# A change to a kernel

A Trainium2 kernel in Tile. Each change is traced through the code before it is run; then its result is given, and at the end why.

## The inputs

From the reference program:

~~~python
D_MODEL = 1024
BATCH = 1
SEQ = 256
DEPTH = 2
DEC_BATCH = 1
DEC_SEQ = 32
PAST_LEN = 512
CHUNK = 64
N_META = 16
H_RET = 4
DK_RET = D_MODEL // 8
DV_RET = 2 * DK_RET
H_SB = 8
D_SB = D_MODEL // 8
Q_BLOCK = 128
POOL_WINDOWS = (2, 4, 8, 16)
N_POOL_GROUPS = 4
D_POOL = D_MODEL
DG_POOL = D_POOL // N_POOL_GROUPS
POOL_BUF = max(POOL_WINDOWS) - 1
N_BRANCH = 3
D_BRANCH = D_MODEL
D_FF = ((8 * D_MODEL // 3 + 127) // 128) * 128
ROPE_BASE = 10000.0
LN_EPS = 1e-5
ALPHA = (2 * DEPTH) ** 0.25
BETA = (8 * DEPTH) ** -0.25
IN_SPLITS = (H_RET * DK_RET, H_RET * DK_RET, H_RET * DV_RET, H_RET * DV_RET,
             H_SB * D_SB, H_SB * D_SB, H_SB * D_SB, D_POOL, N_BRANCH * D_MODEL)
D_IN = sum(IN_SPLITS)
kernel_name = 'hybrid_retention_stickbreak_pool_stream'
_drawn_inputs = setup_inputs
def setup_inputs(seed: int = 0) -> dict:
    key = jax.random.key(seed)
    ks = jax.random.split(key, 20)
    f32 = jnp.float32
    nrm = lambda k, shape: jax.random.normal(k, shape, f32)
    return {
        'x_prompt': nrm(ks[0], (BATCH, SEQ, D_MODEL)),
        'x_sample': nrm(ks[1], (DEC_BATCH, DEC_SEQ, D_MODEL)),
        'cache_sb_k': nrm(ks[2], (DEPTH, DEC_BATCH, PAST_LEN, H_SB, D_SB)),
        'cache_sb_v': nrm(ks[3], (DEPTH, DEC_BATCH, PAST_LEN, H_SB, D_SB)),
        'state_ret': 0.5 * nrm(ks[4], (DEPTH, DEC_BATCH, H_RET, DK_RET, DV_RET)),
        'state_pool': nrm(ks[5], (DEPTH, DEC_BATCH, POOL_BUF, D_POOL)),
        'meta_tokens': nrm(ks[6], (N_META, D_MODEL)),
        'w_in': nrm(ks[7], (DEPTH, D_MODEL, D_IN)) * D_MODEL ** -0.5,
        'ret_norm_g': 1.0 + 0.1 * nrm(ks[8], (DEPTH, H_RET, DV_RET)),
        'pool_mix_w': nrm(ks[9], (DEPTH, N_POOL_GROUPS, DG_POOL, DG_POOL)) * DG_POOL ** -0.5,
        'pool_scale': 1.0 + 0.1 * nrm(ks[10], (DEPTH, D_POOL)),
        'w_branch': nrm(ks[11], (DEPTH, N_BRANCH, D_BRANCH, D_MODEL)) * (D_BRANCH ** -0.5 * BETA),
        'w_out': nrm(ks[12], (DEPTH, D_MODEL, D_MODEL)) * (D_MODEL ** -0.5 * BETA),
        'ffn1_up': nrm(ks[13], (DEPTH, D_MODEL, 2 * D_FF)) * D_MODEL ** -0.5,
        'ffn1_down': nrm(ks[14], (DEPTH, D_FF, D_MODEL)) * (D_FF ** -0.5 * BETA),
        'ffn2_up': nrm(ks[15], (DEPTH, D_MODEL, 2 * D_FF)) * D_MODEL ** -0.5,
        'ffn2_down': nrm(ks[16], (DEPTH, D_FF, D_MODEL)) * (D_FF ** -0.5 * BETA),
        'ln_g': 1.0 + 0.1 * nrm(ks[17], (DEPTH, 3, D_MODEL)),
        'ln_b': 0.02 * nrm(ks[18], (DEPTH, 3, D_MODEL)),
    }
def setup_inputs(seed=0):
    import zlib
    import numpy as np
    out = dict(_drawn_inputs(seed))
    spreads = {}
    factors = {'cache_sb_k': 7.931,
     'cache_sb_v': 3.026,
     'state_pool': 3.698,
     'ret_norm_g': 6.93,
     'pool_scale': 4.793}
    for name, (base, spread) in spreads.items():
        noise = np.random.default_rng([zlib.crc32(name.encode()), seed]).standard_normal(out[name].shape)
        drawn = base * np.exp(spread * noise) if base else spread * noise
        out[name] = jnp.asarray(drawn.astype(out[name].dtype))
    for name, factor in factors.items():
        out[name] = (out[name] * factor).astype(out[name].dtype)
    return out
~~~

## The kernel

This version passes the check below. Parts that the changes do not touch are left out, as marked.

~~~python
import math
from contextlib import ExitStack
import numpy as np
import concourse.bass as bass
import concourse.tile as tile
from concourse import mybir
from concourse._compat import with_exitstack
F32 = mybir.dt.float32
F32R = mybir.dt.float32r
AF = mybir.ActivationFunctionType
ALU = mybir.AluOpType
D = 1024
KD = 8
SEQ = 256
DEPTH = 2
SMP = 32
PAST = 512
META = 16
MP = META + SEQ
T = MP + SMP
HR = 4
DV = 256
HS = 8
POOLB = 15
DFF = 2816
KF = DFF // 128
EPS = 1e-5
ALPHA = (2 * DEPTH) ** 0.25
EPS_S = EPS / (ALPHA * ALPHA)
SCALE = 128.0 ** -0.5
TW = T + 2
UCHUNKS = 16
TPD = 8
NRAW = 5
AHEAD = 3
TPB = 8
NT_T = 16
LN_SET, SIG_SET = "natural_log_exp_and_others", "sigmoid_and_others"
NT_W = 7
def weight_tiles(l):
    out = []
    def chunk(name, pre, ks, n):
        for k in ks:
            out.append((name, pre, k, n))
    for j in range(KF):
        chunk("ffn1_up", (l,), range(KD), j)
        chunk("ffn1_up", (l,), range(KD), KF + j)
    for n in range(KD):
        chunk("ffn1_down", (l,), range(KF), n)
    for g in range(2):
        for base in (32, 40, 24):
            for i in range(4):
                chunk("w_in", (l,), range(KD), base + 4 * g + i)
    for n in range(24):
        chunk("w_in", (l,), range(KD), n)
    for n in range(KD):
        chunk("w_in", (l,), range(KD), 64 + n)
        chunk("w_branch", (l, 1), range(KD), n)
    for n in POOL_ORDER:
        chunk("w_in", (l,), range(KD), 48 + n)
    for n in range(KD):
        chunk("w_in", (l,), range(KD), 56 + n)
        chunk("w_branch", (l, 0), range(KD), n)
    for g in POOL_GROUPS:
        for n in range(2):
            chunk("pool_mix_w", (l, g), range(2), n)
    for n in range(KD):
        chunk("w_in", (l,), range(KD), 72 + n)
        chunk("w_branch", (l, 2), range(KD), n)
    for n in range(KD):
        chunk("w_out", (l,), range(KD), n)
    for j in range(KF):
        chunk("ffn2_up", (l,), range(KD), j)
        chunk("ffn2_up", (l,), range(KD), KF + j)
    for n in range(KD):
        chunk("ffn2_down", (l,), range(KF), n)
    return out
POOL_GROUPS = (3, 2, 1, 0)
POOL_ORDER = tuple(2 * g + i for g in POOL_GROUPS for i in range(2))
def tables():
    t = {}
    t["ident"] = np.eye(128, dtype=np.float32)
    t["ones"] = np.full((128, 128), 1.0 / 1024, np.float32)
    i = np.arange(128)
    low = (i[None, :] < i[:, None]).astype(np.float32)
    t["low"] = low
    d1 = np.zeros((128, 416), np.float32)
    d1[:, 16:144] = 1 - low
    d1[:, 288:416] = 1 - low
    t["d1p"] = d1
    r = np.arange(128) % 32
    c = np.arange(32)
    vn = (c[None, :] < r[:, None]).astype(np.float32)
    cm = np.arange(16)
    vm = ((cm[None, :] < r[:, None]) & (r[:, None] < 16)).astype(np.float32)
    vis = np.concatenate([vn, vm], 1)
    t["vis"] = vis
    d1s = np.zeros((128, 560), np.float32)
    d1s[:, 512:] = 1 - vis
    t["d1s"] = d1s
    half = 64
    inv = np.float32(10000.0) ** (-np.arange(half, dtype=np.float32) / np.float32(half))
    pos = np.concatenate([np.arange(MP), META + PAST + np.arange(SMP)]).astype(np.float32)
    ang = (inv[:, None].astype(np.float32) * pos[None, :]).astype(np.float32)
    cos = np.cos(ang).astype(np.float32)
    sin = np.sin(ang).astype(np.float32)
    cos2 = np.concatenate([cos, cos], 0)
# ... lines 108 to 119 left out
        same = (np.arange(48)[None, :] < 16) == (np.arange(48)[:, None] < 16)
# ... lines 121 to 132 left out
    t["eps"] = np.stack([np.full(128, EPS_S), np.full(128, EPS)], 1).astype(np.float32)
    return t, [float(np.exp(lg[h] * 32.0)) for h in range(HR)]
TABLES, GAMMA32 = tables()
TAB_OFF = {}
# ... lines 137 to 140 left out
TAB_W = _o
VEC_RG, VEC_PS = 96, 112
VEC_W = 128
@with_exitstack
def trunk(ctx, tc, xT, wts, kc_d, vc_d, s0_d, sp_d, vec_d, tab_d, y_d, kv_d, ret_d, pool_d):
    nc = tc.nc
    PSUM = bass.MemoryType.PSUM
    const = ctx.enter_context(tc.tile_pool(name="const", bufs=1))
    quad = ctx.enter_context(tc.tile_pool(name="quad", bufs=21))
    wraw = ctx.enter_context(tc.tile_pool(name="wraw", bufs=NRAW))
    whl = ctx.enter_context(tc.tile_pool(name="whl", bufs=4))
    tmp = ctx.enter_context(tc.tile_pool(name="tmp", bufs=2))
    psd = ctx.enter_context(tc.tile_pool(name="psd", bufs=3, space=PSUM))
    psa = ctx.enter_context(tc.tile_pool(name="psa", bufs=5, space=PSUM))
    V, A, G, PE, SP = nc.vector, nc.scalar, nc.gpsimd, nc.tensor, nc.sync
    def newquad(name, dt=F32):
        return quad.tile([128, 4, TW], dt, tag="q", name=name)
    def pair(name):
        return [newquad(f"{name}{i}") for i in range(2)]
    def pair_r(name):
        return ([newquad(f"{name}h{i}", F32R) for i in range(2)],
                [newquad(f"{name}l{i}", F32R) for i in range(2)])
    def t304(name, dt=F32):
        return tmp.tile([128, T], dt, tag="t", name=name, bufs=NT_T)
    def t560(name, dt=F32):
        return tmp.tile([128, 560], dt, tag="w", name=name, bufs=NT_W)
    def pa():
        return psa.tile([128, 512], F32, tag="a", name="pa")
    def tt(e, out, a, b, op):
        e.tensor_tensor(out=out, in0=a, in1=b, op=op)
    def stt(e, out, a, s, b, op0, op1):
        e.scalar_tensor_tensor(out=out, in0=a, scalar=s, in1=b, op0=op0, op1=op1)
    def act(out, in_, f=AF.Copy, **kw):
        A.activation(out, in_, f, **kw)
    tab = const.tile([128, TAB_W], F32, name="tab")
    vec = const.tile([128, VEC_W], F32, name="vec")
    onesr = const.tile([128, 2, 128], F32R, name="onesr")
    def TB(k):
        o, s = TAB_OFF[k]
        ap = tab[:, o:o + int(np.prod(s))]
        if len(s) == 2:
            ap = ap.rearrange("p (a b) -> p a b", a=s[0])
        return ap
    ident = TB("ident")
    ntiles = wts.shape[0] * TPD
    raws, his, los = {}, {}, {}
    state = {"raw": 0, "blk": 0, "pos": 0}
    def fetch(i):
        if i < wts.shape[0]:
            raws[i] = wraw.tile([128, TPD * 128], F32, tag="raw", name="raw")
            SP.dma_start(out=raws[i], in_=wts[i])
    def prep_hi(b):
        if b * TPB < ntiles:
            hi = whl.tile([128, TPB * 128], F32R, tag="hi", name="whi", bufs=AHEAD + 2)
            act(hi, raws[b])
            his[b] = hi
    def prep_lo(b):
        if b * TPB < ntiles:
            lo = whl.tile([128, TPB * 128], F32R, tag="lo", name="wlo", bufs=AHEAD + 1)
            tt(V, lo, raws[b], his[b].bitcast(F32), ALU.subtract)
            los[b] = lo
            raws.pop(b)
            fetch(b + NRAW)
    def begin(h, hl):
        A.preload_act_table_set(SIG_SET)
        raws[0] = wraw.tile([128, TPD * 128], F32, tag="raw", name="raw")
        parts = ((0, 2), (2, 4), (4, 8))
        for a, b in parts:
            q = slice(a % 4, a % 4 + b - a)
            SP.dma_start(out=raws[0][:, a * 128:b * 128], in_=wts[0, :, a * 128:b * 128])
            SP.dma_start(out=h[a // 4][:, q, 0:T], in_=xT[a // 4, :, q])
        for i in range(1, NRAW):
            fetch(i)
        hi = whl.tile([128, TPB * 128], F32R, tag="hi", name="whi", bufs=AHEAD + 2)
        lo = whl.tile([128, TPB * 128], F32R, tag="lo", name="wlo", bufs=AHEAD + 1)
        for a, b in parts:
            p = slice(a * 128, b * 128)
            act(hi[:, p], raws[0][:, p])
            tt(V, lo[:, p], raws[0][:, p], hi[:, p].bitcast(F32), ALU.subtract)
            for n in range(a, b):
                split(hl[0][n // 4][:, n % 4, 0:T], hl[1][n // 4][:, n % 4, 0:T], h[n // 4][:, n % 4, 0:T])
        his[0], los[0] = hi, lo
        raws.pop(0)
        fetch(NRAW)
        prep_hi(1)
        state["blk"] = 1
    def wtile():
        p = state["pos"]
        state["pos"] += 1
        b = p // TPB
        while state["blk"] <= b + AHEAD:
            prep_hi(state["blk"] + 1)
            prep_lo(state["blk"])
            state["blk"] += 1
        his.pop(b - 1, None)
        los.pop(b - 1, None)
        hi, lo = his[b], los[b]
        o = (p % TPB) * 128
        return hi[:, o:o + 128], lo[:, o:o + 128]
    side = []
    def pump(n=2):
        for g in list(side[:n]):
            try:
                next(g)
            except StopIteration:
                side.remove(g)
    def drain():
        while side:
            pump(2)
    later = []
    def defer(n, fn):
        later.append([n, fn])
    def flush_later():
        for e in list(later):
            later.remove(e)
            e[1]()
    def tick():
        for e in list(later):
            e[0] -= 1
            if e[0] <= 0:
                later.remove(e)
                e[1]()
    stages = []
    def start(gen):
        try:
            next(gen)
            stages.append(gen)
        except StopIteration:
            pass
    def advance():
        for g in list(stages):
            try:
                next(g)
            except StopIteration:
                stages.remove(g)
    def settle():
        while stages:
            advance()
    def dense(xs, c0, c1=T, pool=None, nside=2):
        pump(nside)
        tick()
        ps = pa() if pool == "a" else psd.tile([128, 512], F32, tag="d", name="pd")
        n = len(xs)
        o = ps[:, c0:c1]
        for k, (xh, xl) in enumerate(xs):
            wh, wl = wtile()
            PE.matmul(o, wh, xh[:, c0:c1], start=(k == 0), stop=False)
            PE.matmul(o, wh, xl[:, c0:c1], start=False, stop=False)
            PE.matmul(o, wl, xh[:, c0:c1], start=False, stop=(k == n - 1))
        advance()
        return ps
    def hl_list(hl, n):
        return [(hl[0][k // 4][:, k % 4], hl[1][k // 4][:, k % 4]) for k in range(n)]
    def split(hi, lo, src, e=None):
        act(hi, src)
        tt(e or V, lo, src, hi.bitcast(F32), ALU.subtract)
    def rstd0(y, var, eps_i):
        act(y, var, AF.Ln, bias=TB("eps")[:, eps_i:eps_i + 1])
        act(y, y, AF.Exp, scale=-0.5)
    def rstd1(y, t, var, eps_i):
        tt(V, t, y, y, ALU.mult)
        stt(V, t, var, (EPS_S, EPS)[eps_i], t, ALU.add, ALU.mult)
        V.tensor_scalar(out=t, in0=t, scalar1=-0.5, scalar2=1.5, op0=ALU.mult, op1=ALU.add)
        tt(V, y, y, t, ALU.mult)
    def copy_to(dst, x, b):
        if b is None:
            act(dst, x)
        else:
            act(dst, x, AF.Identity, bias=b)
    def sigmoid_to(dst, x, b):
        if b is None:
            act(dst, x, AF.Sigmoid)
        else:
            act(dst, x, AF.Sigmoid, bias=b)
    def mul_to(dst, x, b, y):
        if b is None:
            tt(V, dst, y, x, ALU.mult)
        else:
            stt(V, dst, x, b, y, ALU.add, ALU.mult)
    def split_t(x):
        n = x.shape[-1]
        hi, lo = t304("st_hi", F32R)[:, 0:n], t304("st_lo", F32R)[:, 0:n]
        split(hi, lo, x)
        return hi, lo
    def mean(i, parts, c):
        p = pa()
        PE.matmul(p[:, c], onesr[:, i], parts[0], start=True, stop=False)
        PE.matmul(p[:, c], onesr[:, i], parts[1], start=False, stop=True)
        return p
    class Norm:
        def __init__(self, h, c0, gi, final=False):
            self.h, self.c0, self.gi, self.final = h, c0, gi, final
            self.c = slice(c0, T)
            self.gb = vec[:, gi * 16:gi * 16 + 16].rearrange("p (n t) -> p n t", t=2)
            self.s, self.q, self.ready = t304("lns"), t304("lnq"), False
            A.preload_act_table_set(LN_SET)
            self.pending, self.used = [], 0
            if not final:
                self.un = pair_r("un")
                for i in range(2):
                    gb = self.gb[:, 4 * i:4 * i + 4]
                    hi, lo = self.un[0][i][:, :, T:TW], self.un[1][i][:, :, T:TW]
                    act(hi, gb)
                    tt(V, lo, gb, hi.bitcast(F32), ALU.subtract)
        def r(self, n):
            return self.h[n // 4][:, n % 4, self.c]
        def chunk(self, n, ps, scale):
            c, r = self.c, self.r(n)
            stt(V, r, ps[:, c], scale, r, ALU.mult, ALU.add)
            if n == 1:
                self.s0 = t304("ln0", F32R)
                tt(G, self.s0[:, c], self.r(0), r, ALU.add)
            elif n == 2:
                p = pa()
                PE.matmul(p[:, c], onesr[:, 0], self.s0[:, c], start=True, stop=True)
                self.piv = t304("lnp")
                act(self.piv[:, c], p[:, c])
            elif n == 3:
                for i in range(4, KD):
                    tt(G, self.r(i), self.r(i), self.piv[:, c], ALU.subtract)
            for i in {3: (0, 1), 4: (2, 3, 4)}.get(n, (n,) if n > 4 else ()):
                start(self.centre(i))
        def centre(self, n):
            c, r = self.c, self.r(n)
            e = V if n >= 6 else G
            if n < 4:
                tt(V, r, r, self.piv[:, c], ALU.subtract)
            if not self.final:
                hi, lo, g = self.un[0][n // 4][:, n % 4, c], self.un[1][n // 4][:, n % 4, c], self.gb[:, n, 0:1]
                act(hi, r, AF.Copy, scale=g)
            sq = t304("sq") if n else self.q
            act(sq[:, c], r, AF.Square)
            if self.final and n == KD - 1:
                self.sq = sq
                return
            if n == 1:
                tt(e, self.s[:, c], self.r(0), r, ALU.add)
# ... lines 378 to 380 left out
            if not self.final:
                stt(V, lo, r, g, hi.bitcast(F32), ALU.mult, ALU.subtract)
            if n:
                tt(e, self.q[:, c], self.q[:, c], sq[:, c], ALU.add)
        def stats(self, p1, p2):
            c = self.c
            self.nm, self.var, self.rs, self.rt = t304("lnn"), t304("lnv"), t304("rs_y"), t304("rs_t")
            nm, v = self.nm[:, c], self.var[:, c]
            act(v, p1[:, c], AF.Square)
            V.tensor_scalar(out=nm, in0=p1[:, c], scalar1=-1.0, scalar2=None, op0=ALU.mult)
            tt(V, v, p2[:, c], v, ALU.subtract)
            rstd0(self.rs[:, c], v, 0)
            if not self.final:
                A.preload_act_table_set(SIG_SET)
        def newton(self):
            c = self.c
            rstd1(self.rs[:, c], self.rt[:, c], self.var[:, c], 0)
        def run(self):
            c = self.c
            parts = [split_t(x[:, c]) for x in (self.s, self.q)]
            yield
            self.stats(*[mean(1, p, c) for p in parts])
            yield
            self.newton()
            self.ready = True
            self.hl = pair_r("hn")
            yield
            yield
            for n in range(KD + 2):
                if n < KD:
                    self.scale(n)
                if 1 <= n <= KD:
                    r, gb = self.r(n - 1), self.gb[:, n - 1]
                    act(r, r, AF.Identity, scale=gb[:, 0:1], bias=gb[:, 1:2])
                    act(self.hl[0][(n - 1) // 4][:, (n - 1) % 4, self.c], r)
                if n >= 2:
                    i, j = (n - 2) // 4, (n - 2) % 4
                    hi, lo = self.hl[0][i][:, j, self.c], self.hl[1][i][:, j, self.c]
                    tt(V, lo, self.r(n - 2), hi.bitcast(F32), ALU.subtract)
                yield
        def scale(self, n):
            r = self.r(n)
            tt(G, r, r, self.nm[:, self.c], ALU.add)
            tt(G, r, r, self.rs[:, self.c], ALU.mult)
        def finish(self):
            c = self.c
            p1, p2 = pa(), pa()
            one = TB("ones")
            PE.matmul(p1[:, c], one, self.s[:, c], start=True, stop=False)
            PE.matmul(p2[:, c], one, self.q[:, c], start=True, stop=False)
            PE.matmul(p1[:, c], one, self.r(KD - 1), start=False, stop=True)
            PE.matmul(p2[:, c], one, self.sq[:, c], start=False, stop=True)
            self.stats(p1, p2)
            for n in range(KD):
                tt(G if n in (2, 5) else V, self.r(n), self.r(n), self.nm[:, c], ALU.add)
            self.newton()
            for n in range(KD):
                r, gb = self.r(n), self.gb[:, n]
                tt(G if n in (3, 5) else V, r, r, self.rs[:, c], ALU.mult)
                if n in (1, 6, 7):
                    V.tensor_scalar(out=r, in0=r, scalar1=gb[:, 0:1], scalar2=gb[:, 1:2], op0=ALU.mult, op1=ALU.add)
                else:
                    act(r, r, AF.Identity, scale=gb[:, 0:1], bias=gb[:, 1:2])
                if n % 2:
                    m = n % 4 - 1
                    SP.dma_start(out=y_d[n // 4, :, m:m + 2], in_=self.h[n // 4][:, m:m + 2, META:T])
        def value(self, ps, c0):
            c = slice(c0, T)
            cc = tmp.tile([128, 2], F32, tag="cc", name="cc", bufs=7)
            V.tensor_copy(cc, ps[:, T:TW])
            t = t304("un")
            stt(V, t[:, c], self.nm[:, c], cc[:, 0:1], ps[:, c], ALU.mult, ALU.add)
            tt(G, t[:, c], t[:, c], self.rs[:, c], ALU.mult)
            return t, cc[:, 1:2]
        def dense(self, c0, epi):
            i = self.used
            self.used += 1
            if i >= UCHUNKS:
                ps = dense(hl_list(self.hl, KD), c0)
                start(epi(ps, None))
                return
            ps = dense(hl_list(self.un, KD), c0, TW, pool="a" if i in (3, 4, 5) else None)
            if i == 0:
                self.gen = self.run()
                side.insert(0, self.gen)
            self.pending.append((ps, c0, epi))
            if i == UCHUNKS - 1:
                while self.gen in side:
                    pump(1)
            k = 0
            while self.ready and self.pending and (k < 2 or i == UCHUNKS - 1):
                p, o, e = self.pending.pop(0)
                start(e(*self.value(p, o)))
                k += 1
    class Plain:
        def __init__(self, hl):
            self.hl = hl
        def dense(self, c0, epi):
            start(epi(dense(hl_list(self.hl, KD), c0), None))
    def ffn(h, src, gi, c0, final):
        c = slice(c0, T)
        nq = (KF + 3) // 4
        sh = [newquad(f"sh{i}", F32R) for i in range(nq)]
        sl = [newquad(f"sl{i}", F32R) for i in range(nq)]
        def gate(box):
            def epi(x, b):
                sg = t304("sg")
                if b is not None:
                    yield
                sigmoid_to(sg[:, c], x[:, c], b)
                if b is not None:
                    yield
                mul_to(sg[:, c], x[:, c], b, sg[:, c])
                box.append(sg)
            return epi
        def up(box, j):
            def epi(x, b):
                if b is not None:
                    yield
                    yield
                sg = box.pop()
                mul_to(sg[:, c], x[:, c], b, sg[:, c])
                hi, lo = sh[j // 4][:, j % 4, c], sl[j // 4][:, j % 4, c]
                act(hi, sg[:, c])
                yield
                tt(G if b is None else V, lo, sg[:, c], hi.bitcast(F32), ALU.subtract)
            return epi
        for j in range(KF):
            box = []
            src.dense(c0, gate(box))
            src.dense(c0, up(box, j))
        settle()
        ss = [(sh[k // 4][:, k % 4], sl[k // 4][:, k % 4]) for k in range(KF)]
        nrm = Norm(h, c0, gi, final)
        for n in range(KD):
            pr = dense(ss, c0)
            nrm.chunk(n, pr, 0.5 / ALPHA)
        settle()
        return nrm
    def sb_load(l, g):
        kc = [newquad("kc") for _ in range(2)]
        vc = [newquad("vc") for _ in range(2)]
        for i in range(2):
            SP.dma_start(out=kc[i].rearrange("p a b -> p (a b)")[:, 0:1024], in_=kc_d[l, 2 * g + i])
            SP.dma_start(out=vc[i].rearrange("p a b -> p (a b)")[:, 0:1024], in_=vc_d[l, 2 * g + i])
        return kc, vc
    def flat(q):
        return q.rearrange("p a b -> p (a b)")
    def vt_of(vt, i):
        return flat(vt[i // 2])[:, (i % 2) * 512:(i % 2) * 512 + 512]
    def v_transposes(vs, i, vt):
        p = pa()
        src = vs[:, i]
        PE.transpose(p[:, 0:128], src[:, 16:144], ident)
        PE.transpose(p[:, 128:256], src[:, 144:272], ident)
        PE.transpose(p[0:32, 256:384], src[:, 0:32], ident)
        PE.transpose(p[0:32, 384:512], src[:, 272:304], ident)
        o = vt_of(vt, i)
        act(o[:, 0:256], p[:, 0:256])
        V.tensor_copy(o[0:32, 256:512], p[0:32, 256:512])
    def sb_sample(c0, ks, qs, kc, vc, vt, oh, ol):
        meta = c0 == 0
        W = 560 if meta else 544
        pz, pn = pa(), pa()
        for i in range(4):
            PE.matmul(pz[32 * i:32 * i + 32, :], qs[:, i, 272:304],
                      flat(kc[i // 2])[:, (i % 2) * 512:(i % 2) * 512 + 512], start=True, stop=True)
        for i in range(4):
            PE.matmul(pn[32 * i:32 * i + 32, 0:32], qs[:, i, 272:304], ks[:, i, 272:304], start=True, stop=True)
            if meta:
                PE.matmul(pn[32 * i:32 * i + 32, 32:48], qs[:, i, 0:32], ks[:, i, 0:16], start=True, stop=True)
        X = t560("X")
        Y = t560("Y")
# ... lines 554 to 559 left out
        V.tensor_tensor_scan(out=rev(X), data0=rev(X), data1=rev(TB("d1s")), initial=1.0,
                             op0=ALU.mult, op1=ALU.max)
        tt(V, Y[:, 0:W - 1], Y[:, 0:W - 1], X[:, 1:W], ALU.mult)
        yield
        p = pa()
        p2 = pa()
        for k in range(4):
            PE.transpose(p[:, k * 128:k * 128 + 128], Y[:, k * 128:k * 128 + 128], ident)
# ... lines 568 to 576 left out
        yield
        po = pa()
        for k in range(5):
            for i in range(4):
                r = slice(32 * i, 32 * i + 32)
                if k < 4:
                    w = wt[:, k * 128 + 32 * i:k * 128 + 32 * i + 32]
                    v = flat(vc[i // 2])[:, (i % 2) * 512 + k * 128:(i % 2) * 512 + k * 128 + 128]
                else:
                    w, v = wn[0:32, r], vt_of(vt, i)[0:32, 384:512]
                PE.matmul(po[r, 0:128], w, v, start=(k == 0), stop=(k == 4))
# ... lines 588 to 596 left out
        yield
        p = pa()
        for k in range(n):
            PE.transpose(p[:, k * 128:k * 128 + 128], ot[:, k * 128:k * 128 + 128], ident)
# ... lines 601 to 604 left out
    def sb_prompt(ks, qs, vt, i, oh, ol):
        pz = pa()
        PE.matmul(pz[:, 0:144], qs[:, i, 16:144], ks[:, i, 0:144], start=True, stop=True)
        PE.matmul(pz[:, 144:416], qs[:, i, 144:272], ks[:, i, 0:272], start=True, stop=True)
        X = t560("X")
        Y = t560("Y")
        W = 416
# ... lines 612 to 616 left out
        V.tensor_tensor_scan(out=rev(X), data0=rev(X), data1=rev(TB("d1p")), initial=1.0,
                             op0=ALU.mult, op1=ALU.max)
        tt(V, Y[:, 0:W - 1], Y[:, 0:W - 1], X[:, 1:W], ALU.mult)
        yield
        p, p2 = pa(), pa()
        PE.transpose(p[:, 0:128], Y[:, 16:144], ident)
        PE.transpose(p[:, 128:256], Y[:, 160:288], ident)
# ... lines 624 to 630 left out
        yield
        po = pa()
        v = vt_of(vt, i)
        PE.matmul(po[:, 0:256], v[:, 0:128], wt[:, 0:256], start=True, stop=False)
        PE.matmul(po[:, 128:256], v[:, 128:256], wt[:, 256:384], start=False, stop=False)
        PE.matmul(po[:, 0:256], v[0:16, 256:384], wm[0:16, 0:256], start=False, stop=True)
        split(oh[:, i, 16:272], ol[:, i, 16:272], po[:, 0:256])
    def rotary(dst, c0, scale=None):
        def epi(ps, b):
            c = slice(c0, T)
            cos, sin = TB("rot")[:, 0, c], TB("rot")[:, 1, c]
            t = t304("rt")
            for o, a, r in ((dst[:, c], ps[:, c], cos), (t[0:64, c], ps[64:128, c], sin[64:128]),
                            (t[64:128, c], ps[0:64, c], sin[0:64])):
                if scale is None:
                    tt(V, o, a, r, ALU.mult)
                else:
                    stt(V, o, a, scale, r, ALU.mult, ALU.mult)
            tt(G, dst[:, c], dst[:, c], t[:, c], ALU.add)
            yield
        return epi
    def vr_transposes(vr, j, vt):
        p = pa()
        src = vr[j // 4][:, j % 4]
        PE.transpose(p[:, 0:128], src[:, 0:128], ident)
        PE.transpose(p[:, 128:256], src[:, 128:256], ident)
        PE.transpose(p[0:48, 256:384], src[:, 256:304], ident)
        h, e = j // 2, j % 2
        hi, lo = [flat(vt[k][h // 2])[:, (h % 2) * 512:(h % 2) * 512 + 512]
                  .rearrange("p (a b) -> p a b", a=2)[:, :, e * 128:e * 128 + 128] for k in range(2)]
        split(hi, lo, p[:, 0:256].rearrange("p (a b) -> p a b", a=2))
        V.tensor_copy(flat(vt[2])[0:48, j * 128:j * 128 + 128], p[0:48, 256:384])
    def ret_head(l, c0, h, qr, kr, vt, s0, od, var):
        vh, vl = [flat(vt[k][h // 2])[:, (h % 2) * 512:(h % 2) * 512 + 512] for k in range(2)]
        vc = flat(vt[2])[0:48, h * 256:h * 256 + 256]
        p, pk = pa(), pa()
        q, k = qr[:, h], kr[:, h]
        PE.matmul(p[:, c0:272], k[:, 0:128], q[:, c0:272], start=True, stop=True)
# ... lines 669 to 683 left out
        qd = tmp.tile([128, SMP], F32, tag="qd", name="qd")
# ... lines 685 to 687 left out
        xbh, xbl = t304("xbh", F32R)[:, 0:272], t304("xbl", F32R)[:, 0:272]
        a = slice(c0, 400)
        act(xah[:, a], xa[:, a])
        act(xbh, xb)
        tt(V, xal[:, a], xa[:, a], xah[:, a].bitcast(F32), ALU.subtract)
        tt(V, xbl, xb, xbh.bitcast(F32), ALU.subtract)
        yield
        o = od[h // 2]
        st = t560("st")
        for e in range(2):
            po = pa()
            s = slice(128 * e, 128 * e + 128)
            s2 = slice(256 + 128 * e, 384 + 128 * e)
            for i, (w, x) in enumerate(((vh, xah), (vh, xal), (vl, xah))):
                PE.matmul(po[:, a], w[:, s], x[:, a], start=(i == 0), stop=False)
            PE.matmul(po[:, 400:432], flat(s0)[:, h * 256 + 128 * e:h * 256 + 128 * e + 128], qd,
                      start=False, stop=False)
            for w, x in ((vh, xbh), (vh, xbl), (vl, xbh)):
                PE.matmul(po[:, 128:400], w[:, s2], x, start=False, stop=False)
            PE.matmul(po[:, 256:432], vc[:, s], xc[0:48, 0:176], start=False, stop=True)
            act(o[:, 2 * (h % 2) + e, c0:272], po[:, c0:272])
            act(o[:, 2 * (h % 2) + e, 272:304], po[:, 400:432])
            V.tensor_copy(st[:, s], po[:, 272:400])
        pst = pa()
        PE.matmul(pst[:, 0:256], xc[0:48, 176:304], vc, start=True, stop=True)
        stt(V, st[:, 256:512], flat(s0)[:, h * 256:h * 256 + 256], GAMMA32[h], pst[:, 0:256], ALU.mult, ALU.add)
        G.dma_start(out=ret_d[l, h], in_=st[:, 0:512])
        c = slice(c0, T)
        o0, o1 = o[:, 2 * (h % 2), c], o[:, 2 * (h % 2) + 1, c]
        sm = t304("rsm")
# ... lines 718 to 720 left out
        pm = mean(0, sm, c)
        tt(V, o0, o0, pm[:, c], ALU.subtract)
        tt(V, o1, o1, pm[:, c], ALU.subtract)
        s0q, s1q = t304("sq"), t304("sq")
        act(s0q[:, c], o0, AF.Square)
# ... lines 726 to 732 left out
    def ret_finish(c0, od, var, gs, oh, ol):
        c = slice(c0, T)
        y = newquad("rsy")
        t = newquad("rst")
# ... lines 737 to 740 left out
        for k in range(2):
            b = slice(2 * k, 2 * k + 2)
            rstd1(y[:, b, c], t[:, b, c], var[:, b, c], 1)
            yield
            last = None
            for j in [*range(4 * k, 4 * k + 4), None]:
# ... lines 747 to 752 left out
                if last:
                    tt(V, last[0], last[1], last[2].bitcast(F32), ALU.subtract)
                last = (lo, o, hi)
                yield
    def inter(a, b):
        gens = [a, b]
        while gens:
            for g in list(gens):
                try:
                    next(g)
                except StopIteration:
                    gens.remove(g)
            yield
    def ret_all(l, c0, qr, kr, vtr, s0, od, var, gs, rh, rl):
        for k in range(2):
            yield from inter(*[ret_head(l, c0, 2 * k + i, qr, kr, vtr, s0, od, var) for i in range(2)])
        for i in range(2):
            rh.append(newquad("rh", F32R))
            rl.append(newquad("rl", F32R))
        yield from ret_finish(c0, od, var, gs, rh, rl)
    def pool_chunk(l, n, ps, sp, pl, ph, plo, np_, c0):
# ... lines 774 to 785 left out
        lo = 0
# ... lines 787 to 791 left out
        if c0 == 0:
            tt(G, src[:, 16:32], src[:, 16:32], TB("corr")[:, g], ALU.mult)
        pd = t304("pd")
        def rest():
            stt(V, pd[:, c0:272], src[:, 16 + c0:288], 1.0 / w, u[:, 16 + c0:288], ALU.mult, ALU.subtract)
            stt(V, pd[:, 272:304], src[:, 304:336], 1.0 / w, u[:, 304:336], ALU.mult, ALU.subtract)
            c = slice(c0, T)
            split(ph[n // 4][:, n % 4, c], plo[n // 4][:, n % 4, c], pd[:, c])
        defer(3, rest)
    def branch(b, hl, br, c0, mix, mhl):
        c = slice(c0, T)
        bs = hl_list(br, KD)
        def fin(n, gt, pp):
            m = mix[n // 4][:, n % 4, c]
            if b == 1:
                tt(V, m, gt[:, c], pp[:, c], ALU.mult)
                return
            tt(V, gt[:, c], gt[:, c], pp[:, c], ALU.mult)
            late = mhl is not None and n == KD - 1
            if not late:
                yield
            tt(V if late else G, m, m, gt[:, c], ALU.add)
            if mhl is not None:
                if not late:
# ... lines 816 to 818 left out
                if not late:
                    yield
                tt(V, lo, m, hi.bitcast(F32), ALU.subtract)
        for n in range(KD):
            pg = dense(hl, c0)
            gt = t304("gt")
            act(gt[:, c], pg[:, c], AF.Sigmoid)
            start(fin(n, gt, dense(bs, c0)))
    with tc.manual_schedule():
        h, hl = pair("x"), pair_r("x")
        begin(h, hl)
        defer(6, lambda: SP.dma_start(out=vec, in_=vec_d))
        defer(9, lambda: SP.dma_start(out=tab, in_=tab_d))
        G.memset(onesr[:, 0].bitcast(F32), 1.0 / 256)
        G.memset(onesr[:, 1].bitcast(F32), 1.0 / 1024)
        src = Plain(hl)
        for l in range(DEPTH):
            last = l == DEPTH - 1
            c0 = META if last else 0
            c = slice(c0, T)
            nrm = ffn(h, src, l * 3, 0, False)
            oh, ol = [], []
            for g in range(2):
                kc, vc = sb_load(l, g)
                ks, vs, qs = newquad("ks"), newquad("vs"), newquad("qs")
                vt = [newquad("vt") for _ in range(2)]
                def k_epi(i, ks=ks, g=g):
                    def epi(x, b):
                        if b is not None:
                            yield
                        copy_to(ks[:, i, 0:T], x[:, 0:T], b)
                        if i == 3:
                            defer(3, lambda: SP.dma_start(out=kv_d[l, 0, g], in_=ks[:, :, 0:T]))
                    return epi
                def v_epi(i, vs=vs, vt=vt, g=g):
                    def epi(x, b):
                        if b is not None:
                            yield
                        copy_to(vs[:, i, 0:T], x[:, 0:T], b)
                        defer(2, lambda: v_transposes(vs, i, vt))
                        if i == 3:
                            defer(3, lambda: SP.dma_start(out=kv_d[l, 1, g], in_=vs[:, :, 0:T]))
                    return epi
                def q_epi(i, qs=qs):
                    def epi(x, b):
                        if b is not None:
                            yield
                        copy_to(qs[:, i, c], x[:, c], b)
                    return epi
                for i in range(4):
                    nrm.dense(0, k_epi(i))
                for i in range(4):
                    nrm.dense(0, v_epi(i))
                for i in range(4):
                    nrm.dense(c0, q_epi(i))
                oh.append(newquad("oh", F32R))
                ol.append(newquad("ol", F32R))
                def sb_tasks(g=g, ks=ks, qs=qs, kc=kc, vc=vc, vt=vt):
                    settle()
                    side.append(sb_sample(c0, ks, qs, kc, vc, vt, oh[g], ol[g]))
                    for i in range(4):
                        side.append(sb_prompt(ks, qs, vt, i, oh[g], ol[g]))
                defer(4 - 3 * g, sb_tasks)
            xs = hl_list(nrm.hl, KD)
            qr, kr = newquad("qr"), newquad("kr")
            for i in range(HR):
# ... lines 885 to 890 left out
            s0 = newquad("s0")
            SP.dma_start(out=flat(s0)[:, 0:1024], in_=s0_d[l])
            for j in range(KD):
                p = dense(xs, 0)
                act(vr[j // 4][:, j % 4, 0:T], p[:, 0:T])
                defer(2, lambda j=j: vr_transposes(vr, j, vtr))
            gs = pair("gs")
            for j in range(KD):
                p = dense(xs, c0)
                sg = t304("sg")
                act(sg[:, c], p[:, c], AF.Sigmoid)
# ... lines 902 to 906 left out
            rh, rl = [], []
            side.append(ret_all(l, c0, qr, kr, vtr, s0, od, var, gs, rh, rl))
            mix = pair("mix")
            branch(1, xs, (oh, ol), c0, mix, None)
            settle()
            sp = tmp.tile([128, 8, 16], F32, tag="spool", name="spool", bufs=1)
            SP.dma_start(out=sp, in_=sp_d[l])
            np_ = tmp.tile([128, 2, 8, POOLB], F32, tag="npool", name="npool", bufs=1)
            ph, plo = pair_r("pl")
            for n in POOL_ORDER:
                p = dense(xs, 0)
                pool_chunk(l, n, p, sp, None, ph, plo, np_, c0)
            defer(4, lambda np_=np_: SP.dma_start(out=pool_d[l], in_=np_))
            drain()
            branch(0, xs, (rh, rl), c0, mix, None)
            oph, opl = pair_r("op")
            for g in POOL_GROUPS:
# ... lines 924 to 944 left out
def kernel(**inputs):
# ... lines 946 to 949 left out
    xT = x.T.reshape(2, 4, 128, T).transpose(0, 2, 1, 3)
    tiles = [t for l in range(DEPTH) for t in weight_tiles(l)]
    wts = np.empty((len(tiles) // TPD, 128, TPD, 128), np.float32)
    for i, (name, pre, k, n) in enumerate(tiles):
        wts[i // TPD, :, i % TPD] = a[name][pre][k * 128:k * 128 + 128, n * 128:n * 128 + 128]
    wts = wts.reshape(len(tiles) // TPD, 128, TPD * 128)
# ... lines 956 to 970 left out
    args = [nc.dram_tensor(k, v.shape, mybir.dt.from_np(v.dtype), kind="ExternalInput").ap()
            for k, v in arrays.items()]
    args += [nc.dram_tensor(k, s, F32, kind="ExternalOutput").ap() for k, s in outs.items()]
# ... lines 974 to 985 left out
~~~

## The check

Each version is built for the chip and then run in the instruction-level simulator with its race detector on. The run must end, and the outputs must be finite and agree with the reference within bounds. A version can fail by a data race, a semaphore race, a deadlock, NaN or inf, wrong values, a read of memory that it has not written, or a refusal by the build. The simulator fills memory that was never written with NaN and refuses most reads of bytes that still belong to an earlier tile. Tile gives a tile its slot at its first write; tiles of one tag take their slots in the order in which the code first writes them, while other ready work may be reordered; a deadlock over slots is found when the kernel is built.

## Change 1, to the kernel above

~~~diff
--- before.py
+++ after.py
@@ -37,20 +37,25 @@
 NT_T = 16
 LN_SET, SIG_SET = "natural_log_exp_and_others", "sigmoid_and_others"
 NT_W = 7
+LEAD, LEAD_K = 3, (range(0, 6), range(6, KD))
+FIRST, FIRST_K = 2, (range(0, 2), range(2, 4), range(4, KD))
 def weight_tiles(l):
     out = []
     def chunk(name, pre, ks, n):
         for k in ks:
             out.append((name, pre, k, n))
-    for j in range(KF):
-        chunk("ffn1_up", (l,), range(KD), j)
-        chunk("ffn1_up", (l,), range(KD), KF + j)
+    def product(name, ns, first=False):
+        n, parts = (FIRST, FIRST_K) if first else (LEAD, LEAD_K)
+        for ks in parts:
+            for i in ns[:n]:
+                chunk(name, (l,), ks, i)
+        for i in ns[n:]:
+            chunk(name, (l,), range(KD), i)
+    ups = [i for j in range(KF) for i in (j, KF + j)]
+    product("ffn1_up", ups, l == 0)
     for n in range(KD):
         chunk("ffn1_down", (l,), range(KF), n)
-    for g in range(2):
-        for base in (32, 40, 24):
-            for i in range(4):
-                chunk("w_in", (l,), range(KD), base + 4 * g + i)
+    product("w_in", [base + 4 * g + i for g in range(2) for base in (32, 40, 24) for i in range(4)])
     for n in range(24):
         chunk("w_in", (l,), range(KD), n)
     for n in range(KD):
@@ -69,9 +74,7 @@
         chunk("w_branch", (l, 2), range(KD), n)
     for n in range(KD):
         chunk("w_out", (l,), range(KD), n)
-    for j in range(KF):
-        chunk("ffn2_up", (l,), range(KD), j)
-        chunk("ffn2_up", (l,), range(KD), KF + j)
+    product("ffn2_up", ups)
     for n in range(KD):
         chunk("ffn2_down", (l,), range(KF), n)
     return out
@@ -203,27 +206,30 @@
             fetch(b + NRAW)
     def begin(h, hl):
         A.preload_act_table_set(SIG_SET)
-        raws[0] = wraw.tile([128, TPD * 128], F32, tag="raw", name="raw")
-        parts = ((0, 2), (2, 4), (4, 8))
-        for a, b in parts:
-            q = slice(a % 4, a % 4 + b - a)
-            SP.dma_start(out=raws[0][:, a * 128:b * 128], in_=wts[0, :, a * 128:b * 128])
-            SP.dma_start(out=h[a // 4][:, q, 0:T], in_=xT[a // 4, :, q])
-        for i in range(1, NRAW):
+        for i in range(2):
+            raws[i] = wraw.tile([128, TPD * 128], F32, tag="raw", name="raw")
+        parts = ((0, 0, 2, (0, 2)), (0, 2, 4, None), (0, 4, 8, (2, 4)), (1, 0, 4, (4, 6)), (1, 4, 8, (6, 8)))
+        for i, a, b, x in parts:
+            SP.dma_start(out=raws[i][:, a * 128:b * 128], in_=wts[i, :, a * 128:b * 128])
+            if x:
+                q = slice(x[0] % 4, x[0] % 4 + 2)
+                SP.dma_start(out=h[x[0] // 4][:, q, 0:T], in_=xT[x[0] // 4, :, q])
+        for i in range(2, NRAW):
             fetch(i)
-        hi = whl.tile([128, TPB * 128], F32R, tag="hi", name="whi", bufs=AHEAD + 2)
-        lo = whl.tile([128, TPB * 128], F32R, tag="lo", name="wlo", bufs=AHEAD + 1)
-        for a, b in parts:
+        for i in range(2):
+            his[i] = whl.tile([128, TPB * 128], F32R, tag="hi", name="whi", bufs=AHEAD + 2)
+            los[i] = whl.tile([128, TPB * 128], F32R, tag="lo", name="wlo", bufs=AHEAD + 1)
+        for i, a, b, x in parts:
             p = slice(a * 128, b * 128)
-            act(hi[:, p], raws[0][:, p])
-            tt(V, lo[:, p], raws[0][:, p], hi[:, p].bitcast(F32), ALU.subtract)
-            for n in range(a, b):
+            act(his[i][:, p], raws[i][:, p])
+            tt(V, los[i][:, p], raws[i][:, p], his[i][:, p].bitcast(F32), ALU.subtract)
+            for n in range(*(x or (0, 0))):
                 split(hl[0][n // 4][:, n % 4, 0:T], hl[1][n // 4][:, n % 4, 0:T], h[n // 4][:, n % 4, 0:T])
-        his[0], los[0] = hi, lo
-        raws.pop(0)
-        fetch(NRAW)
-        prep_hi(1)
-        state["blk"] = 1
+        for i in range(2):
+            raws.pop(i)
+            fetch(NRAW + i)
+        prep_hi(2)
+        state["blk"] = 2
     def wtile():
         p = state["pos"]
         state["pos"] += 1
@@ -289,6 +295,25 @@
             PE.matmul(o, wl, xh[:, c0:c1], start=False, stop=(k == n - 1))
         advance()
         return ps
+    def dense_lead(specs, parts, between=None):
+        out = []
+        for p, ks in enumerate(parts):
+            for i, (xs, c0, c1, pool) in enumerate(specs):
+                if p == 0:
+                    pump(2)
+                    tick()
+                    out.append(pa() if pool == "a" else psd.tile([128, 512], F32, tag="d", name="pd"))
+                o = out[i][:, c0:c1]
+                for k in ks:
+                    (xh, xl), (wh, wl) = xs[k], wtile()
+                    PE.matmul(o, wh, xh[:, c0:c1], start=(k == 0), stop=False)
+                    PE.matmul(o, wh, xl[:, c0:c1], start=False, stop=False)
+                    PE.matmul(o, wl, xh[:, c0:c1], start=False, stop=(k == len(xs) - 1))
+                if p == len(parts) - 1:
+                    advance()
+            if p == 0 and between:
+                between()
+        return out
     def hl_list(hl, n):
         return [(hl[0][k // 4][:, k % 4], hl[1][k // 4][:, k % 4]) for k in range(n)]
     def split(hi, lo, src, e=None):
@@ -334,7 +359,7 @@
             self.gb = vec[:, gi * 16:gi * 16 + 16].rearrange("p (n t) -> p n t", t=2)
             self.s, self.q, self.ready = t304("lns"), t304("lnq"), False
             A.preload_act_table_set(LN_SET)
-            self.pending, self.used = [], 0
+            self.pending, self.lead, self.used = [], [], 0
             if not final:
                 self.un = pair_r("un")
                 for i in range(2):
@@ -452,6 +477,9 @@
             stt(V, t[:, c], self.nm[:, c], cc[:, 0:1], ps[:, c], ALU.mult, ALU.add)
             tt(G, t[:, c], t[:, c], self.rs[:, c], ALU.mult)
             return t, cc[:, 1:2]
+        def begin(self):
+            self.gen = self.run()
+            next(self.gen)
         def dense(self, c0, epi):
             i = self.used
             self.used += 1
@@ -459,10 +487,14 @@
                 ps = dense(hl_list(self.hl, KD), c0)
                 start(epi(ps, None))
                 return
+            if i < LEAD:
+                self.lead.append((c0, epi))
+                if i == LEAD - 1:
+                    specs = [(hl_list(self.un, KD), o, TW, None) for o, _ in self.lead]
+                    self.pending += [(p, o, e) for p, (o, e) in zip(dense_lead(specs, LEAD_K, self.begin), self.lead)]
+                    side.insert(0, self.gen)
+                return
             ps = dense(hl_list(self.un, KD), c0, TW, pool="a" if i in (3, 4, 5) else None)
-            if i == 0:
-                self.gen = self.run()
-                side.insert(0, self.gen)
             self.pending.append((ps, c0, epi))
             if i == UCHUNKS - 1:
                 while self.gen in side:
@@ -474,8 +506,15 @@
                 k += 1
     class Plain:
         def __init__(self, hl):
-            self.hl = hl
+            self.hl, self.lead = hl, []
         def dense(self, c0, epi):
+            if len(self.lead) < FIRST:
+                self.lead.append(epi)
+                if len(self.lead) == FIRST:
+                    specs = [(hl_list(self.hl, KD), c0, T, None)] * FIRST
+                    for p, e in zip(dense_lead(specs, FIRST_K), self.lead):
+                        start(e(p, None))
+                return
             start(epi(dense(hl_list(self.hl, KD), c0), None))
     def ffn(h, src, gi, c0, final):
         c = slice(c0, T)
~~~

### Trace

1. The hunks, in order.
 - Constants and `weight_tiles`: `product` reorders chunks of `ffn1_up`, the first `w_in` group and `ffn2_up`. This touches the DRAM layout of `wts`.
 - `begin`: two raw tiles are loaded in pieces, hi/lo are made for blocks 0 and 1, and `state["blk"]` becomes 2. Tags `raw`, `hi`, `lo` and the x quads.
 - `dense_lead`: two or three accumulation groups open at once, one `psd` bank each.
 - `Norm.__init__`, `Norm.begin`, `Norm.dense`: the first 3 products run together, the first step of `run` is made between the parts, and `side.insert` comes after all three.
 - `Plain.dense`: the first 2 products run together.

2. Weight order. For layer 0, `product` writes ks (0,1) for columns 0 and KF, then (2,3) for both, then 4..7 for both. `dense_lead` walks `parts`, then specs, then `ks`, and calls `wtile()` once per k. Positions 0,1 / 2,3 / 4,5 / 6,7 / 8..11 / 12..15 match. For LEAD, 6+6+6 then 2+2+2 gives 24 tiles, which is 3 blocks, so alignment on 8 holds afterwards. The `w_in` list runs g, base, i, as the calls do. Closed.

3. `begin`. Do the pieces cover everything? Raw 0 gets 0:2, 2:4, 4:8; raw 1 gets 0:4, 4:8; x gets (0,2), (2,4), (4,6), (6,8). Hi holds 0,1 and, after `prep_hi(2)`, 2; lo holds 0,1. The first `wtile` has b=0 and adds hi 3,4 and lo 2,3: 5 hi slots and 4 lo slots, exactly AHEAD+2 and AHEAD+1. Fetches 5 and 6 take the slots of raws 0 and 1, whose readers are written before. `prep_lo(2)` fetches 7. Closed.

4. PSUM flags in `dense_lead`. Each group has its own [128,512] fp32 tile, one bank. `start=(k == 0)` occurs only in part 0 of each group. The Trainium skill's PSUM page says a first-matmul flag clears bits of its own bank and written quadrants only, so interleaving across banks loses nothing. The last `stop` is at k=7. `psd` has 3 slots and LEAD is 3; the earlier `psd` tiles were read by `chunk`. Closed.

5. Plain epilogues. `gate` with b None appends to `box` before `up` pops it, since the zip starts them in that order. In Norm, `pending` keeps the order, and gate stands before up in `stages`. Closed.

6. Does `next(self.gen)` read `s` and `q` too early? It is called after part 0, before any `advance`. `ffn` ends with `settle()`. The lines before the other Norm's use are left out. There the old first product already read chunk 7's `lo`, and in `centre` the add into `self.q` follows that `lo` write without a yield. Closed.

7. Steps of `run` against products, `w_in` of layer 0, one pump per product:
 - Before: split at product 1, stats 2, newton 3, the empty yield 4, loop n=0 at 5, so n=6 at product 11.
 - After: split between the parts of the lead, then no pump until product 3 because `side.insert(0, self.gen)` comes after `dense_lead`. Stats 3, newton 4, empty 5, n=0 at 6, n=5 at 11, n=6 at 12, n=9 at 15.
 
 Pending: after product 4 the chunks 0,1 are consumed, after 5 chunks 2,3, after 6 chunks 4,5, after 7 chunks 6,7. Product 6 needs the `psd` slot of 0, which is free. `cc` peaks at 2 of 7. At product 15, `while self.gen in side` ends the generator. PSUM and `cc` close.

8. What else hangs on that shift by one? The `hn` quads are first written inside the loop: `hl[0][0]` at n=1, `hl[1][0]` at n=2, `hl[0][1]` at n=5 (chunk 4), `hl[1][1]` at n=6, by `tt(V, lo, self.r(n - 2), ...)`. Before, the fourth came at product 11, ahead of `sb_load(l, 1)`. Now it comes at product 12, behind `sb_load(l, 1)`, which runs right after product 11 and whose DMAs write four quads.

9. Quads live after product 11, of `bufs=21`:
 - `h`: 2.
 - `un`: 4, all read by every product to 15.
 - `hn`: 3 written.
 - group 0: kc 2, vc 2, ks, vs, qs, vt 2, total 9. `vt[1]` is written by the transposes of chunk 6 at product 10's tick, and `qs` at product 9's `advance`.
 
 That is 18. `oh`/`ol` are unwritten, because `sb_tasks` comes at product 15's tick (`defer(4 - 3 * g, ...)`). The x and sh/sl quads have no later reader. None of group 0's quads can go before its stick-breaking tasks run.

10. The first writes that follow, in code order: kc, vc, kc take slots 19, 20, 21. The second vc must wait for a release, and the earliest releases are the `un` quads, whose last reader is PE's product 15. Then comes `hl[1][1]`, written by VectorE in product 12's pump. It stands behind that vc in the tag, so it needs a second release, again after product 15.

11. Can PE reach the end of product 15 while VectorE stands there? Each product takes one block. When product 11 entered its block, `while state["blk"] <= b + AHEAD` had made lo tiles up to the block of product 14. The lo of product 15's block is made in `wtile` at product 12, after the pump, thus behind the waiting `tt` on VectorE. Product 15's `PE.matmul(o, wl, ...)` needs it. Also, product 15 needs the `psd` slot of product 12, freed by `value` on VectorE, behind the same instruction. The cycle: VectorE waits for a `un` slot, the slot waits for PE's product 15, product 15 waits for VectorE. In code order nothing behind it on VectorE overtakes.

12. Was the old order free of this? With 19 live, kc and vc took 20 and 21. The later kc and vc waited on SP, and ks waited on ScalarE at product 13's `advance`. By then hi and lo of product 15's block had been made in product 12's `wtile`, before ScalarE's wait, and VectorE stayed free to empty `psd`. Raw blocks were already fetched well past 15. Product 15 could finish, so the count of 21 agrees with the passing code and the cycle is new.

13. Could the scheduler lift the later VectorE work over the waiting write? The body stands in `with tc.manual_schedule():`, which points to code order per engine. Were such reordering done, the cycle would open; this is the remaining doubt. `ffn` as a consumer of Norm has no `sb_load` between products, only its sh/sl quads, for which there is room, so the shift does no harm there.

14. Weighing. Weight order, hi/lo rotation, PSUM groups and epilogue order all close. The one fault is the late first write of `hn`'s fourth quad, on every schedule that keeps code order, in layer 0's first `w_in` products. The forecast is a slot deadlock, found at build.

Verdict before the run: it deadlocks (chance of passing: 12 in 100).

### Result

The version deadlocked.

~~~text
DeadlockException: Deadlock detected!
Tile hnl1_2573 (needed by I-2968, InstTensorTensor from kernel.py::173) is waiting for a slot of tag 'q' of pool 'quad' (bufs=21); all of that tag's slots are held by hnh0_2570, hnh1_2571, hnl0_2572, kc_2405, kc_2406, kc_2951, kc_2952, ks_2413, qs_2415, unh0_1662, unh1_1663, unl0_1664, unl1_1665, vc_2407, vc_2408, vc_2953, vc_2954, vt_2416, vt_2417, x0_81, x1_82.
Tile raw_2974 (needed by I-2975, InstDMACopy from kernel.py::194) is waiting for a slot of tag 'raw' (without tag= or offset=, a tile's tag is its name) of pool 'wraw' (bufs=5); all of that tag's slots are held by raw_2712, raw_2760, raw_2818, raw_2874, raw_2917.
Tile pd_3090 (needed by I-3097, InstMatmult from kernel.py::293) is waiting for a slot of tag 'd' of pool 'psd' (bufs=3); all of that tag's slots are held by pd_2969, pd_3011, pd_3051.
If the tiles on a line above must be live at the same time, raise bufs= for their tag or give some of them another tag.
  line 1013, in kernel: with tile.TileContext(nc) as tc:
~~~

## Trying a fix

Steps 7, 8 and 11 found it: hnl1_2573 is that fourth quad, behind kc_2951 to vc_2954. Vs is free already, so both vc fit and hnl1 alone waits in tag q. A second step after the lead restores product 11 for every Norm.

~~~diff
--- before.py
+++ after.py
@@ -494,4 +494,5 @@
                     self.pending += [(p, o, e) for p, (o, e) in zip(dense_lead(specs, LEAD_K, self.begin), self.lead)]
                     side.insert(0, self.gen)
+                    next(self.gen)
                 return
             ps = dense(hl_list(self.un, KD), c0, TW, pool="a" if i in (3, 4, 5) else None)
~~~

Stats now follows the lead, newton falls at product 3 and n=6 at product 11, as in the passing kernel, so all four hn quads are written before sb_load(l, 1). Eighteen quads are then live; the last vc waits on SP for un, as before the change. The psa pool gets its two mean tiles ahead of products 3 to 5, as before. The risk is a fault that the build's deadlock hid; the rest of the trace closes. Chance of passing: 87 in 100.

The patched version passed the check.

The run confirms that the second step cures the deadlock and that no second fault hid behind it; the patched version was not run on a chip. The reordered weights and the leads stay. The two mean products of `stats` stand directly behind the lead's matmuls, before product 3, as they did without the patch. The patch covers every `Norm`, so no other printed place needs mending.

## Why change 1 failed

Tiles of one tag get their slots in the order of their first writes, so a write that moves behind a group of loads also moves behind their slots. If the next release then depends on work that stands behind the waiting write on its engine, and `tc.manual_schedule()` keeps that engine in code order, nothing can break the wait.

Before the change, `side.insert(0, self.gen)` followed product 0, so n=6 fell in product 11, ahead of `sb_load(l, 1)`. By the count of 18, the last `vc` load then lacked a slot on SP and the next `ks` lacked one on ScalarE, but no VectorE write did.

On a chip. The build stops while the instructions are being ordered, so no program exists and nothing reaches a chip.

The trace in hindsight. The forecast was right. Steps 7, 8 and 11 decided it.

Step 9, "That is 18": 17. `vs` is absent from the holders; its last reader, the `kv_d` store, is issued in product 11's tick. So "None of group 0's quads can go" is false too.

Step 10, "The second vc must wait": `vc_2953` and `vc_2954` both hold slots, and `hnl1` needs one release, not "a second release".

Step 12, "With 19 live, kc and vc took 20 and 21": by the same count (not run) 18, so kc, vc, kc take 19 to 21 and only the last vc waits. "hi and lo of product 15's block" both in product 12: hi was made in product 11.

Step 6 leaned on left-out lines. The message settles step 13's doubt: nothing overtook I-2968.

To carry over. When a change shifts a side generator against the code around it, check whether the first write of any tile moves behind loads that fill the same tag. If it does, count the live tiles at that point and see whether the next release depends on the engine that would wait.
